# A change to a kernel

A Trainium2 kernel in Tile. Each change is traced through the code before it is run; then its result is given, and at the end why.

## The inputs

From the reference program:

~~~python
D_MODEL = 1024
BATCH = 1
SEQ = 256
DEPTH = 4
DEC_BATCH = 1
DEC_SEQ = 64
PAST_LEN = 256
CHUNK = 64
N_MIXERS = 3
N_RET = (DEPTH + 2) // 3
N_POOL = (DEPTH + 1) // 3
N_ATT = DEPTH // 3
D_FF = 2816
EPS = 1e-6
RET_HEADS = 4
RET_DK = D_MODEL // RET_HEADS
RET_DV = 2 * D_MODEL // RET_HEADS
ROPE_BASE = 10000.0
POOL_WINDOWS = (2, 4, 8, 16)
POOL_GROUPS = 4
POOL_GC = D_MODEL // POOL_GROUPS
POOL_BUF = 15
ATT_HEADS = 16
ATT_HD = D_MODEL // ATT_HEADS
LEFT_CHUNKS = 8
BAND_ROWS = LEFT_CHUNKS * CHUNK
REL_MIN = -(CHUNK - 1)
REL_MAX = 256
REL_SIZE = REL_MAX - REL_MIN + 1
NEG_INF = -1e30
kernel_name = 'hybrid_streaming_encoder_step'
F32 = jnp.float32
_drawn_inputs = setup_inputs
def setup_inputs(seed: int = 0) -> dict:
    key = jax.random.key(seed)
    ks = jax.random.split(key, 26)
    def nrm(k, shape, scale):
        return jax.random.normal(k, shape, F32) * scale
    wc = min(BAND_ROWS, PAST_LEN)
    d = D_MODEL
    return {
        'x_prompt': nrm(ks[0], (BATCH, SEQ, d), 1.0),
        'x_sample': nrm(ks[1], (DEC_BATCH, DEC_SEQ, d), 1.0),
        'c_prompt': nrm(ks[2], (BATCH, d), 1.0),
        'c_sample': nrm(ks[3], (DEC_BATCH, d), 1.0),
        'state_ret': nrm(ks[4], (N_RET, DEC_BATCH, RET_HEADS, RET_DK, RET_DV), 0.5),
        'state_pool': nrm(ks[5], (N_POOL, DEC_BATCH, POOL_BUF, d), 1.0),
        'cache_att_k': nrm(ks[6], (N_ATT, DEC_BATCH, wc, ATT_HEADS, ATT_HD), 1.0),
        'cache_att_v': nrm(ks[7], (N_ATT, DEC_BATCH, wc, ATT_HEADS, ATT_HD), 1.0),
        'norm_g': 1.0 + nrm(ks[8], (DEPTH, 3, d), 0.02),
        'ada_w': nrm(ks[9], (DEPTH, d, 9 * d), 0.5 * d ** -0.5),
        'ada_b': nrm(ks[10], (DEPTH, 9 * d), 0.02),
        'ffn1_w_in': nrm(ks[11], (DEPTH, d, 2 * D_FF), d ** -0.5),
        'ffn1_w_out': nrm(ks[12], (DEPTH, D_FF, d), D_FF ** -0.5),
        'ffn2_w_in': nrm(ks[13], (DEPTH, d, 2 * D_FF), d ** -0.5),
        'ffn2_w_out': nrm(ks[14], (DEPTH, D_FF, d), D_FF ** -0.5),
        'ret_w_in': nrm(ks[15], (N_RET, d, 6 * d), d ** -0.5),
        'ret_w_out': nrm(ks[16], (N_RET, 2 * d, d), (2 * d) ** -0.5),
        'ret_gn_g': 1.0 + nrm(ks[17], (N_RET, RET_HEADS, RET_DV), 0.02),
        'pool_w': nrm(ks[18], (N_POOL, POOL_GROUPS, POOL_GC, POOL_GC), POOL_GC ** -0.5),
        'pool_b': nrm(ks[19], (N_POOL, d), 0.02),
        'pool_scale': 1.0 + nrm(ks[20], (N_POOL, d), 0.02),
        'att_w_qkv': nrm(ks[21], (N_ATT, d, 3 * d), d ** -0.5),
        'att_w_o': nrm(ks[22], (N_ATT, d, d), d ** -0.5),
        'att_q_g': 1.0 + nrm(ks[23], (N_ATT, ATT_HD), 0.02),
        'att_k_g': 1.0 + nrm(ks[24], (N_ATT, ATT_HD), 0.02),
        'att_rel_bias': nrm(ks[25], (N_ATT, ATT_HEADS, REL_SIZE), 0.5),
    }
def setup_inputs(seed=0):
    import zlib
    import numpy as np
    out = dict(_drawn_inputs(seed))
    spreads = {}
    factors = {'cache_att_k': 2.8, 'ret_gn_g': 8.0, 'pool_b': 4.746, 'pool_scale': 8.0, 'att_q_g': 8.0}
    for name, (base, spread) in spreads.items():
        noise = np.random.default_rng([zlib.crc32(name.encode()), seed]).standard_normal(out[name].shape)
        drawn = base * np.exp(spread * noise) if base else spread * noise
        out[name] = __import__('jax').numpy.asarray(drawn.astype(out[name].dtype))
    for name, factor in factors.items():
        out[name] = (out[name] * factor).astype(out[name].dtype)
    return out
~~~

## The kernel

This version passes the check below. Parts that the changes do not touch are left out, as marked.

~~~python
import heapq
from collections import deque
from contextlib import ExitStack
import numpy as np
import concourse.bass as bass
import concourse.tile as tile
from concourse import mybir
from concourse._compat import with_exitstack
F32 = mybir.dt.float32
F32R = mybir.dt.float32r
I32 = mybir.dt.int32
AF = mybir.ActivationFunctionType
ALU = mybir.AluOpType
AX = mybir.AxisListType
PSUM = bass.MemoryType.PSUM
P = 128
D = 1024
KT = D // P
NP_, NS = 256, 64
NT = NP_ + NS
SEQS = ((0, NP_), (NP_, NT))
TOKT = ((0, 128), (128, 256), (256, 320))
FULLT = ((0, 128), (128, 256), (192, 320))
NB = NT + 2
NPOOL = NB + 16
XW, TW = 352, 336
DEPTH = 4
DFF = 2816
FT = DFF // P
EPS = 1e-6
RH, RDK, RDV = 4, 256, 512
WINDOWS = (2, 4, 8, 16)
NBUF = 15
NPAIR = 8
HD = 64
REL_MIN, REL_MAX = -63, 256
NEG = -1e30
GAMMA = [1.0 - 2.0 ** (-5.0 - h) for h in range(RH)]
SUBS = []
for _i in range(DEPTH):
    SUBS += [("ffn1", _i), (("ret", "pool", "att")[_i % 3], _i), ("ffn2", _i)]
PE_STEP = 1
ROOM_IN = {"ffn": 0.70, "poo": 0.0, "att": 0.0}
ROOM_NORM = 0.2
ROOM_OUT = {"ffn": 0.6, "ret": 0.5, "poo": 0.0, "att": 0.3}
ROOM_RET = (1, 0, 0, 0, 0, 0, 0, 0, 0, 1, 2, 0)
AHEAD = 3
NRAW, NTWIN, NWIDE = 6, 24, 2
NSPLIT = AHEAD + 1
NORMED_FROM, NORMED_STEP = 8, 2
STAT_AT, SPREAD_AT = 5, 8
RET_DELAYS = (7, 8, 8, 4, 5, 8, 13, 2, 18, 14, 2, 20)
ATT_DELAYS = (3, 6, 8, 10, 12, 13, 14, 15)
ATT_GAP, V_DELAY = 3, 5
RET_EARLY, ATT_EARLY = (9,), (4,)
ATT_LATE = 5
JOINT = tuple((m, kt, h) for kt in range(6) for m, h in ((0, (0, 1)), (1, (0, 1)), (2, (0,))))
JOINT += tuple((m, kt, h) for m, h in ((0, (0, 1)), (1, (0, 1)), (2, (0,))) for kt in (6, 7))
JOINT += tuple((2, kt, (1,)) for kt in range(KT))
def sub_tiles(kind, layer):
    j = layer // 3
    out = []
    if kind in ("ffn1", "ffn2"):
        wi, wo = kind + "_w_in", kind + "_w_out"
        joint = kind == "ffn2" and layer % 3 == 1
        steps = tuple((m, kt, (0, 1)) for m in range(3 if joint else 0, FT) for kt in range(KT))
        for m, kt, halves in (JOINT if joint else ()) + steps:
            out += [(wi, layer, kt, i * DFF + m * P) for i in halves]
        for m in range(KT):
            for kt in range(FT):
                out.append((wo, layer, kt, m * P))
    elif kind == "ret":
        for h in range(RH):
            for base, n, w in ((0, 2, RDK), (D, 2, RDK), (2 * D, 4, RDV), (4 * D, 4, RDV)):
                for m in range(n):
                    for kt in range(KT):
                        out.append(("ret_w_in", j, kt, base + h * w + m * P))
        out += [("ret_w_out", j, kt, m * P) for m, kt in out_order(4 * RH, RET_EARLY)]
    elif kind == "pool":
        for g in range(4):
            for kt in range(2):
                for m in range(2):
                    out.append(("pool_w", (j, g), kt, m * P))
    else:
        for hp, part in att_columns():
            for base in ((0, D), (2 * D,))[part]:
                for kt in range(KT):
                    out.append(("att_w_qkv", j, kt, base + hp * P))
        out += [("att_w_o", j, kt, m * P) for m, kt in out_order(NPAIR, ATT_EARLY)]
    return out
def out_order(nk, early):
    cuts = (0, *early, nk)
    out = [(m, kt) for a, b in zip(cuts, cuts[1:]) for m in range(4) for kt in range(a, b)]
    return out + [(m, kt) for m in range(4, KT) for kt in range(nk)]
def att_columns():
    out = [(0, 0), (1, 0), (0, 1), (1, 1)]
    for hp in range(2, NPAIR):
        out += [(hp, 0)] if hp >= ATT_LATE else [(hp, 0), (hp, 1)]
    return out + [(hp, 1) for hp in range(ATT_LATE, NPAIR)]
def chunk_starts(subs):
    starts, n = [], 0
    for kind, layer in subs:
        starts.append(n)
        n += len(sub_tiles(kind, layer)) // 8
    return starts, n
def ada_plan(subs):
    starts, total = chunk_starts(subs)
    due, room = {}, [0.0] * total
    for n, (kind, layer) in enumerate(subs):
        w_in = {"ffn1": 44, "ffn2": 44, "ret": 48, "att": 24, "pool": 0}[kind]
        size = len(sub_tiles(kind, layer)) // 8
        due[3 * n + 2] = starts[n] + w_in
        if n + 1 < len(subs):
            due[3 * n + 3] = starts[n] + max(w_in, size - 3)
            due[3 * n + 4] = starts[n] + w_in
        for c in range(size):
            if 3 <= c < size - 2:
                own = ROOM_IN if c < w_in else ROOM_OUT
                room[starts[n] + c] = ROOM_RET[c % 12] if kind == "ret" and c < w_in else own[kind[:3]]
                if kind[:3] == "ffn" and c < 2 * NORMED_FROM:
                    room[starts[n] + c] = ROOM_NORM
    order = sorted(due, key=lambda v: (due[v], v))
    got = np.concatenate([[0.0], np.cumsum(room)])
    plan = {}
    on_pe, done = [], 0
    for v in order:
        if got[due[v] - 2] >= done + KT:
            for t in range(KT):
                done += 1
                c = max(1, int(np.searchsorted(got, done - 1e-6)) - 1)
                plan.setdefault(c, []).append(("d", v, t))
        else:
            on_pe.append(v)
    at = 1.0
    for i, v in enumerate(on_pe):
        rest = min((due[u] - 2 - at) / (KT / PE_STEP * (k + 1)) for k, u in enumerate(on_pe[i:]))
        for kt in range(0, KT, PE_STEP):
            plan.setdefault(int(at), []).append(("a", v, kt))
            at += max(0.0, rest)
    return plan
def ada_layout(subs):
    return {v: what for todo in ada_plan(subs).values() for what, v, _ in todo} | {0: "a", 1: "a"}
class Consts:
    def __init__(self):
        self.at, self.parts, self.n = {}, [], 0
    def add(self, name, a):
        a = np.asarray(a, np.float32).reshape(P, -1)
        self.at[name] = (self.n, self.n + a.shape[1])
        self.parts.append(a)
        self.n += a.shape[1]
def constants():
    c = Consts()
    c.add("ident", np.eye(P))
    blk = np.zeros((P, 2))
    blk[:64, 0] = 1.0
    blk[64:, 1] = 1.0
    c.add("blk", blk)
    c.add("ones", np.ones((P, 1)))
    own = (np.arange(P) >= NP_ - NPOOL + P) & (np.arange(P) < NT - NPOOL + P)
    c.add("own", own)
    c.add("rest", ~own)
    return c
# ... lines 163 to 179 left out
def windows():
    out = np.zeros((P, 4, 448))
    for g, w in enumerate(WINDOWS):
        for i in range(NP_):
            for p in range(max(0, i - w + 1), i + 1):
                r, c = (p, i) if p < P else (p - P, 256 + i - P)
                out[r, g, c] = 1.0 / min(i + 1, w) - (p == i)
        first = P - NPOOL
        for i in range(NS):
            c = 384 + i
            for p in range(i - w + 1, i + 1):
                row = first + NP_ + p if p >= 0 else first + NB + NBUF + p
                out[row, g, c] = 1.0 / w - (p == i)
            out[first + NT + 1, g, c] = min(i + 1, w) / w - 1.0
    return out.astype(np.float32)
CONSTS, TABLES = constants(), tables()
class Stream:
    def __init__(self, k, subs):
        self.k, self.nc = k, k.nc
        self.plan = ada_plan(subs)
        _, self.total = chunk_starts(subs)
        self.units = [("a", 1, kt) for kt in range(KT)]
        self.units += [("a", 0, kt) for kt in range(6)] + [("m", 0)] + [("a", 0, kt) for kt in range(6, 8)]
# ... lines 203 to 215 left out
    def load(self):
        if self.next_load >= len(self.units):
            return
        u = self.units[self.next_load]
        self.next_load += 1
        t = self.k.raw.tile([P, 1024], F32, tag="raw", name="raw")
        src = self.k.wmain[u[1]] if u[0] == "m" else self.k.wada[u[1], u[2]]
        self.nc.sync.dma_start(out=t, in_=src)
        self.loaded.append((u, t))
    def take(self, u):
        got, t = self.loaded.popleft()
        assert got == u, (got, u)
        return t
    def split_hi(self, c):
        if c < self.total:
            t = self.take(("m", c))
            hi = self.k.split.tile([P, 1024], F32R, tag="hi", name="hi")
            self.nc.scalar.activation(out=hi, in_=t, func=AF.Copy)
            self.split_t[c] = [hi, t]
    def split_lo(self, c):
        if c < self.total:
            hi, t = self.split_t[c]
            lo = self.k.split.tile([P, 1024], F32R, tag="lo", name="lo")
            self.nc.vector.tensor_tensor(out=lo, in0=t, in1=hi.bitcast(F32), op=ALU.subtract)
            self.load()
            self.split_t[c][1] = lo
    def next_tile(self):
        return self.next_tiles(1)
# ... lines 244 to 259 left out
        hi, lo = self.split_t[self.chunk]
# ... lines 261 to 263 left out
class Kernel:
    def __init__(self, ctx, tc, a, subs):
        self.tc, self.nc, self.a = tc, tc.nc, a
        self.subs = subs
        self.wmain, self.wada = a["wmain"], a["wada"]
        self.now, self.queued, self.queue = 0, 0, []
        self.rx_at = 0
        self.unfinished = self.hid = None
        one = self.one = ctx.enter_context(tc.tile_pool(name="one", bufs=1))
        self.raw = ctx.enter_context(tc.tile_pool(name="raw", bufs=NRAW))
        self.split = ctx.enter_context(tc.tile_pool(name="split", bufs=NSPLIT))
        self.mod = ctx.enter_context(tc.tile_pool(name="mod", bufs=4))
        self.small = ctx.enter_context(tc.tile_pool(name="small", bufs=2))
        self.twin = ctx.enter_context(tc.tile_pool(name="twin", bufs=NTWIN))
        self.wide = ctx.enter_context(tc.tile_pool(name="wide", bufs=NWIDE))
        self.mm = ctx.enter_context(tc.tile_pool(name="mm", bufs=2, space=PSUM))
        self.wk = ctx.enter_context(tc.tile_pool(name="wk", bufs=3, space=PSUM))
        self.adap = ctx.enter_context(tc.tile_pool(name="adap", bufs=1, space=PSUM))
        def load(name, shape):
            t = one.tile(shape, F32, tag=name, name=name)
            self.nc.sync.dma_start(out=t, in_=a[name])
            return t
        nc = self.nc
        self.ct = load("ct", [P, KT, 2])
        self.stream = Stream(self, subs)
        self.x = load("xt", [P, KT, NT])
        self.norm_g = load("norm_gt", [P, 3 * DEPTH, KT, 1])
        self.ada_b = load("ada_bt", [P, 9 * DEPTH, KT, 1])
        cst = load("cst", [P, CONSTS.n])
        one.tile([P, 8], F32, tag="line", name="line")
        self.ident, self.blk, self.ones = cst[:, 0:P], cst[:, P:P + 2], cst[:, P + 2:P + 3]
        self.own, self.rest = cst[:, P + 3:P + 4], cst[:, P + 4:P + 5]
        def load_late():
            self.cb = load("cb", [P, 2, D])
            self.at(6, lambda: nc.scalar.activation(out=self.cb, in_=self.cb, func=AF.Silu))
            tab = load("tab", [P, TABLES.n])
            self.vecs = load("vecs", [P, 52])
            def const(name, *dims):
                lo, hi = TABLES.at[name]
                ap = tab[:, lo:hi]
                return ap.rearrange("p (a b) -> p a b", b=dims[1]) if dims else ap
            self.cos, self.sin = const("cos"), const("sin")
            self.dec, self.kdec = const("dec", RH, 256), const("kdec", RH, 3)
            self.qdec = const("qdec", RH, NS)
        self.load_late = load_late
        self.junk = one.tile([P, D], F32, tag="junk", name="junk")
        self.xh = one.tile([P, KT, XW], F32R, tag="xh", name="xh")
        self.xl = one.tile([P, KT, XW], F32R, tag="xl", name="xl")
        self.rx = one.tile([P, NPOOL], F32, tag="rx", name="rx")
        self.acc = one.tile([P, 384], F32, tag="acc", name="acc")
        self.cpad = one.tile([P, KT, 32], F32, tag="cpad", name="cpad")
# ... lines 315 to 319 left out
    def mm3(self, out, hi, lo, xh, xl, start, stop):
        t = self.nc.tensor
        t.matmul(out=out, lhsT=hi, rhs=xh, start=start, stop=False)
        t.matmul(out=out, lhsT=hi, rhs=xl, start=False, stop=False)
        t.matmul(out=out, lhsT=lo, rhs=xh, start=False, stop=stop)
    def keep_going(self, n):
        ps = self.wk.tile([P, 512], F32, tag="wk", name="idle")
        for _ in range(n):
            self.nc.tensor.matmul(out=ps[:, 0:NT], lhsT=self.xh[:, 0, 0:P], rhs=self.xl[:, 0, 0:NT], start=True, stop=True)
    def banks(self):
        return self.mm.tile([P, 2, 512], F32, tag="mm", name="mm")
    def pair(self):
        t = self.banks()
        return t[:, 0], t[:, 1], t
    def bank(self):
        return self.banks()[:, 0]
    def four_banks(self):
        t = (self.banks(), self.banks())
        return [t[i % 2][:, i // 2] for i in range(4)]
    def spare_bank(self):
        return self.adap.tile([P, 512], F32, tag="ada", name="spare")
    def twins(self, name, dt=F32, n=2):
        return self.twin.tile([P, n, TW], dt, tag="twin", name=name)
    def single(self, name):
        return self.wide.tile([P, NT], F32, tag="wide", name=name)
    def parts(self, src):
        t = self.twins("part", F32R)
        hi, lo = t[:, 0, 0:NT], t[:, 1, 0:NT]
        self.nc.scalar.activation(out=hi, in_=src, func=AF.Copy)
        self.nc.vector.tensor_tensor(out=lo, in0=src, in1=hi.bitcast(F32), op=ALU.subtract)
        return hi, lo
    def parts_later(self, src, done):
        t = self.twins("part", F32R)
        hi, lo = t[:, 0, 0:NT], t[:, 1, 0:NT]
        self.nc.scalar.activation(out=hi, in_=src, func=AF.Copy)
        def rest():
            self.nc.vector.tensor_tensor(out=lo, in0=src, in1=hi.bitcast(F32), op=ALU.subtract)
            done((hi, lo))
        self.at(1, rest)
    def rsqrt(self, m, n):
        v = self.nc.vector
        y = self.small.tile([P, n], F32, tag=f"y{n}", name="y")
        hm = self.small.tile([P, n], F32, tag=f"hm{n}", name="hm")
        t = self.small.tile([P, n], F32, tag=f"nt{n}", name="nt")
# ... lines 364 to 371 left out
    def at(self, delay, f):
        self.queued += 1
        heapq.heappush(self.queue, (self.now + delay, self.queued, f))
    def after_norm(self, delay, f):
        self.at(max(delay, self.rx_at - self.now), f)
    def tick(self):
        self.now += 1
        while self.queue and self.queue[0][0] <= self.now:
            heapq.heappop(self.queue)[2]()
    def flush(self):
        while self.queue:
            heapq.heappop(self.queue)[2]()
    def ada_pe(self, v, kts):
        nc = self.nc
        for kt in kts:
            if kt == 0:
                self.ada_ps = self.adap.tile([P, 512], F32, tag="ada", name="ada")[:, 0:256]
# ... lines 389 to 393 left out
        if kts[-1] == KT - 1:
            tr = self.small.tile([P, KT, 32], F32, tag="adat", name="adat", bufs=1)
            nc.vector.transpose(out=tr.rearrange("p t s -> p (t s)"), in_=self.ada_ps)
            o = self.mod.tile([P, KT, 2], F32, tag=f"mod{v % 3}", name="mod")
            self.ada_end(v, o, tr[:, :, 0:2])
    def ada_dve(self, v, i):
        nc = self.nc
        if i == 0:
            self.modv[v] = self.mod.tile([P, KT, 2], F32, tag=f"mod{v % 3}", name="mod")
        t = self.stream.take(("d", v, i))
        for s in range(2):
            nc.vector.scalar_tensor_tensor(out=self.junk, in0=t, scalar=1.0, in1=self.cb[:, s], op0=ALU.mult,
                                           op1=ALU.mult, accum_out=self.modv[v][:, i, s:s + 1])
        self.stream.load()
        if i == KT - 1:
            self.ada_end(v, self.modv[v], self.modv[v])
    def ada_end(self, v, o, src):
        tt = self.nc.vector
        n, what = divmod(v, 3)
        dims = [P, KT, 2]
        tt.tensor_tensor(out=o, in0=src, in1=self.ada_b[:, v].to_broadcast(dims), op=ALU.add)
        kind = self.subs[n][0]
        if what == 1:
            tt.scalar_tensor_tensor(out=o, in0=o, scalar=1.0, in1=self.norm_g[:, n].to_broadcast(dims),
                                    op0=ALU.add, op1=ALU.mult)
        elif what == 2 and kind in ("ffn1", "ffn2"):
            tt.tensor_scalar(out=o, in0=o, scalar1=0.5, scalar2=None, op0=ALU.mult)
        self.modv[v] = o
    def operand_hi(self, n, t):
        g = self.modv[3 * n + 1]
        for s, (b, e) in enumerate(SEQS):
            self.nc.scalar.activation(out=self.xh[:, t, b:e], in_=self.x[:, t, b:e], func=AF.Copy,
                                      scale=g[:, t, s:s + 1])
    def operand_lo(self, n, t):
        g = self.modv[3 * n + 1]
        for s, (b, e) in enumerate(SEQS):
            self.nc.vector.scalar_tensor_tensor(
                out=self.xl[:, t, b:e], in0=self.x[:, t, b:e], scalar=g[:, t, s:s + 1],
                in1=self.xh[:, t, b:e].bitcast(F32), op0=ALU.mult, op1=ALU.subtract)
    def square(self, t):
        sq = self.acc if t == 0 else self.single("sq")
        self.nc.scalar.activation(out=sq[:, 0:NT], in_=self.x[:, t, :], func=AF.Square)
        return sq
    def add_square(self, t, sq):
        if t:
            self.nc.vector.tensor_tensor(out=self.acc[:, 0:NT], in0=self.acc[:, 0:NT], in1=sq[:, 0:NT], op=ALU.add)
    def shift_columns(self, n):
        nc = self.nc
        b = self.modv[3 * n]
        nc.scalar.activation(out=self.xh[:, :, NT:NB], in_=b, func=AF.Copy)
        nc.vector.tensor_tensor(out=self.xl[:, :, NT:NB], in0=b, in1=self.xh[:, :, NT:NB].bitcast(F32), op=ALU.subtract)
    def rstd(self, cols):
        ps = self.wk.tile([P, 512], F32, tag="wk", name="stat")
        for k, (b, e) in enumerate(cols):
            self.nc.tensor.matmul(out=ps[:, k:k + 1], lhsT=self.acc[:, b:e], rhs=self.ones, start=True, stop=True)
        m = self.small.tile([P, 3], F32, tag="m3", name="m3")
        self.nc.vector.tensor_scalar(out=m, in0=ps[:, 0:3], scalar1=1.0 / D, scalar2=EPS, op0=ALU.mult, op1=ALU.add)
        return self.rsqrt(m, 3)
    def begin(self, stat_at=STAT_AT, spread_at=SPREAD_AT):
        nc = self.nc
        st = {}
        def stat():
            st["y"] = self.rstd(tuple((P * k, P * k + P) for k in range(3)))
        def spread():
            y = st["y"]
            ps = self.wk.tile([P, 512], F32, tag="wk", name="rps")
            for k, (b, e) in enumerate(TOKT):
                nc.tensor.matmul(out=ps[:, b:e], lhsT=y[:, k:k + 1].to_broadcast([P, P]), rhs=self.ident[:, 0:e - b],
                                 start=True, stop=True)
            nc.vector.tensor_copy(out=self.rx[:, 0:NT], in_=ps[:, 0:NT])
        self.at(stat_at, stat)
        self.at(spread_at, spread)
        self.rx_at = self.now + spread_at
    def residual(self, n, m, ps, gain=None):
        nc = self.nc
        pooled = gain is not None
        if not pooled:
            self.finish_operand()
        g = self.modv[3 * n + 2] if gain is None else gain
        for s, (b, e) in enumerate(SEQS):
            nc.vector.scalar_tensor_tensor(out=self.x[:, m, b:e], in0=ps[:, b:e], scalar=g[:, m, s:s + 1],
                                           in1=self.x[:, m, b:e], op0=ALU.mult, op1=ALU.add)
        if pooled:
            self.finish_operand()
        self.after_residual(n, m)
    def after_residual(self, n, m):
        if n + 1 == len(self.subs):
            self.nc.scalar.dma_start(out=self.a["yt"][:, m], in_=self.x[:, m])
            return
        self.operand_hi(n + 1, m)
        sq = self.square(m)
        def rest():
            self.operand_lo(n + 1, m)
            self.add_square(m, sq)
        self.unfinished = rest
        if m == KT - 1:
            self.finish_operand()
        else:
            self.at(1, self.finish_operand)
    def finish_operand(self):
        f, self.unfinished = self.unfinished, None
        if f is not None:
            f()
    def project(self, ps, ncol=NB):
        for kt in range(KT):
            hi, lo = self.stream.next_tile()
            self.mm3(ps[:, 0:ncol], hi, lo, self.xh[:, kt, 0:ncol], self.xl[:, kt, 0:ncol], kt == 0, kt == KT - 1)
    def normed(self, ps):
        n = ps.shape[1]
        t = self.twins("twin", n=n)
        self.nc.vector.tensor_tensor(out=t[:, :, 0:NB], in0=ps[:, :, 0:NB],
                                     in1=self.rx[:, None, 0:NB].to_broadcast([P, n, NB]), op=ALU.mult)
        return [t[:, i] for i in range(n)]
    def shifted(self, t, func=AF.Identity):
        for s, (b, e) in enumerate(SEQS):
            self.nc.scalar.activation(out=t[:, b:e], in_=t[:, b:e], func=func, bias=t[:, NT + s:NT + s + 1])
        return t
    def normed_operand(self, n, nh, nl):
        nc = self.nc
        g, b = self.modv[3 * n + 1], self.modv[3 * n]
        def high(kt):
            u = self.single("normed")
            nc.vector.tensor_tensor(out=u, in0=self.x[:, kt], in1=self.rx[:, 0:NT], op=ALU.mult)
            for s, (c0, c1) in enumerate(SEQS):
                nc.scalar.activation(out=u[:, c0:c1], in_=u[:, c0:c1], func=AF.Identity, scale=g[:, kt, s:s + 1],
                                     bias=b[:, kt, s:s + 1])
            nc.scalar.activation(out=nh[:, kt], in_=u, func=AF.Copy)
            self.at(1, lambda: nc.vector.tensor_tensor(out=nl[:, kt], in0=u, in1=nh[:, kt].bitcast(F32),
                                                       op=ALU.subtract))
        for kt in range(KT):
            self.after_norm(self.rx_at - self.now + 3 + NORMED_STEP * kt, lambda kt=kt: high(kt))
    def ffn_evac(self, ps, hid, normed=False):
        nc = self.nc
        def combine(g, u, out):
            nc.vector.tensor_tensor(out=out, in0=u, in1=g, op=ALU.mult)
            self.parts_later(out, hid.append)
        if normed:
            t = self.twins("twin")
            g, u = t[:, 0, 0:NT], t[:, 1, 0:NT]
            nc.scalar.activation(out=g, in_=ps[0][:, 0:NT], func=AF.Silu)
            self.at(1, lambda: combine(g, ps[1][:, 0:NT], u))
            return
        if ps[2] is not None:
            g, u = self.normed(ps[2])
        else:
            t = self.twins("twin")
            g, u = t[:, 0], t[:, 1]
            for z, b in zip((g, u), ps):
                nc.vector.tensor_tensor(out=z[:, 0:NB], in0=b[:, 0:NB], in1=self.rx[:, 0:NB], op=ALU.mult)
        self.shifted(g, AF.Silu)
        self.shifted(u)
        self.at(2, lambda: combine(g[:, 0:NT], u[:, 0:NT], u[:, 0:NT]))
    def ffn_step(self, ps, kt, halves=(0, 1), operand=None):
        xh, xl = (t[:, kt] for t in operand or (self.xh[:, :, 0:NB], self.xl[:, :, 0:NB]))
        for i in halves:
            hi, lo = self.stream.next_tile()
            self.mm3(ps[i][:, 0:xh.shape[1]], hi, lo, xh, xl, kt == 0, kt == KT - 1)
    def ffn_joint(self, before):
        hid = self.hid = []
        self.begin(9, 11)
        ps = [self.pair(), self.pair(), [self.spare_bank(), None, None]]
        for m, kt, halves in JOINT:
            if m == 0:
                for f in before.get(kt, ()):
                    f()
            if halves == (1,) and kt == 0:
                ps[m][1] = self.wk.tile([P, 512], F32, tag="wk", name="half")
            self.ffn_step(ps[m], kt, halves)
            if kt == KT - 1 and 1 in halves:
                self.after_norm(1, lambda m=m: self.ffn_evac(ps[m], hid))
    def ffn(self, n):
        with self.tc.tile_pool(name=f"ffn{n}", bufs=1) as fp:
            self.ffn_in(fp, n)
            self.ffn_out(n)
    def ffn_in(self, fp, n):
        hid, first = self.hid, 3
        if hid is None:
            hid = self.hid = []
            first = 0
            self.begin()
        operand = [fp.tile([P, KT, NT], F32R, tag=name, name=name) for name in ("nh", "nl")]
        self.normed_operand(n, *operand)
        for m in range(first, FT):
            ps = self.pair()
            normed = m >= NORMED_FROM
            for kt in range(KT):
                self.ffn_step(ps, kt, operand=operand if normed else None)
            self.after_norm(1, lambda ps=ps, normed=normed: self.ffn_evac(ps, hid, normed))
    def ffn_out(self, n):
        hid, self.hid = self.hid, None
        pool_next = n + 1 < len(self.subs) and self.subs[n + 1][0] == "pool"
        for m in range(KT):
            po = self.bank()
            for kt in range(FT):
                hi, lo = self.stream.next_tile()
                if m == KT - 1 and kt == 0:
                    if n + 1 < len(self.subs):
                        self.shift_columns(n + 1)
                if pool_next and m == 3 and kt == 0:
                    self.old_rows()
                if kt >= len(hid):
                    self.flush()
                h, l = hid[kt]
                self.mm3(po[:, 0:NT], hi, lo, h, l, kt == 0, kt == FT - 1)
            self.residual(n, m, po)
    def retention(self, n, layer):
        nc, a, j = self.nc, self.a, layer // 3
        with self.tc.tile_pool(name=f"ret{n}", bufs=2) as rp:
            y1 = [None] * (4 * RH)
            self.begin()
            for h in range(RH):
                self.retention_head(rp, j, h, y1)
            self.out_projection(n, 4 * RH, RET_EARLY, y1)
    def retention_head(self, rp, j, h, y1):
        nc, a = self.nc, self.a
        q, k, v, g, o, on = [], [], [], [], [], []
        vt = rp.tile([P, 3, RDV], F32, tag="vt", name="vt", bufs=1)
        kd = rp.tile([P, 3, RDK], F32, tag="kd", name="kd", bufs=1)
        sd = rp.tile([P, 448 + 2 * NS], F32, tag="sd", name="sd", bufs=1)
        mv = self.small.tile([P, 3, 2], F32, tag="mv", name="mv")
        def wk():
            return self.wk.tile([P, 512], F32, tag="wk", name="wk")
        def linear(ps, dst):
            dst += [self.shifted(t) for t in self.normed(ps)]
        def gated(ps):
            g.extend(self.shifted(t, AF.Silu) for t in self.normed(ps))
        def rotate(z):
            z0, z1 = (t[:, 0:NT] for t in z)
            r = self.twins("rot")
            r0, r1 = r[:, 0, 0:NT], r[:, 1, 0:NT]
            v_ = nc.vector.tensor_tensor
            v_(out=r0, in0=z0, in1=self.cos, op=ALU.mult)
            v_(out=r1, in0=z1, in1=self.sin, op=ALU.mult)
            v_(out=r0, in0=r0, in1=r1, op=ALU.subtract)
            v_(out=z0, in0=z0, in1=self.sin, op=ALU.mult)
            v_(out=z1, in0=z1, in1=self.cos, op=ALU.mult)
            v_(out=r1, in0=z0, in1=z1, op=ALU.add)
            z[:] = [r0, r1]
        def halves(t):
            return ((0, P, 0),) if t < 2 else ((NS, P, NS), (NS, P, 0))
        def k_rows(ts):
            ps = wk()
            for i, t in enumerate(ts):
                b, e = FULLT[t]
                for d in range(2):
                    nc.tensor.transpose(out=ps[:, 256 * i + P * d:256 * i + P * d + P], in_=k[d][:, b:e],
                                        identity=self.ident)
            for i, t in enumerate(ts):
                for b, e, o in halves(t):
                    nc.scalar.activation(out=kd[o:o + e - b, t, :], in_=ps[b:e, 256 * i:256 * i + 256], func=AF.Copy,
                                         scale=self.kdec[b:e, h, t:t + 1])
        def v_rows(t):
            b, e = FULLT[t]
            ps = wk()
            for i in range(4):
                nc.tensor.transpose(out=ps[:, P * i:P * i + P], in_=v[i][:, b:e], identity=self.ident)
            for b, e, o in halves(t):
                nc.scalar.activation(out=vt[o:o + e - b, t, :], in_=ps[b:e, :], func=AF.Copy)
        def scores():
            ps = wk()
# ... lines 654 to 665 left out
        def attend(t):
            ps = wk()
            pairs = (((sd[:, 0:128], vt[:, 0]),), ((sd[:, 128:256], vt[:, 0]), (sd[:, 256:384], vt[:, 1])),
                     ((sd[:, 384:512], s0[:, 0]), (sd[:, 448:576], s0[:, 1]), (sd[:, 320:448], vt[:, 2])))[t]
            for i, (w, x) in enumerate(pairs):
                nc.tensor.matmul(out=ps, lhsT=w, rhs=x, start=i == 0, stop=i == len(pairs) - 1)
            o.append(ps)
            st = self.small.tile([P, 6], F32, tag="bn", name="bn")
            nc.vector.bn_stats(out=st, in_=ps)
            nc.vector.bn_aggr(out=mv[:, t, :], in_=st)
        def group_norm():
            m = self.small.tile([P, 3], F32, tag="gnm", name="gnm")
            nc.vector.tensor_scalar(out=m, in0=mv[:, :, 1], scalar1=EPS, scalar2=None, op0=ALU.add)
            y = self.rsqrt(m, 3)
            nb = self.small.tile([P, 3], F32, tag="gnb", name="gnb")
            nc.vector.scalar_tensor_tensor(out=nb, in0=mv[:, :, 0], scalar=-1.0, in1=y, op0=ALU.mult, op1=ALU.mult)
            for t in range(3):
                u = rp.tile([P, RDV], F32, tag="on", name="on", bufs=3)
                nc.scalar.activation(out=u, in_=o[t], func=AF.Identity, scale=y[:, t:t + 1], bias=nb[:, t:t + 1])
                on.append(u)
        def gate(i):
            ps = wk()
            for t in (2, 0, 1):
                b, e = FULLT[t]
                nc.tensor.transpose(out=ps[:, b:e], in_=on[t][:, P * i:P * i + P], identity=self.ident)
            c = 16 * j + 4 * h + i
            y = self.single("y")
            nc.vector.scalar_tensor_tensor(out=y, in0=ps[:, 0:NT], scalar=self.vecs[:, c:c + 1], in1=g[i][:, 0:NT],
                                           op0=ALU.mult, op1=ALU.mult)
            y1[4 * h + i] = self.parts(y)
        def state_prompt(d):
            ps = wk()
            for t in range(2):
                nc.tensor.matmul(out=ps, lhsT=kd[:, t, P * d:P * d + P], rhs=vt[:, t], start=t == 0, stop=t == 1)
            st = rp.tile([P, RDV], F32, tag="st", name="st", bufs=2)
            nc.scalar.activation(out=st, in_=ps, func=AF.Copy)
            nc.gpsimd.dma_start(out=a["ret_p"][j, h, d], in_=st)
        def state_sample():
            ps = [wk(), wk()]
            for d in range(2):
                r = slice(NS * d, NS * d + NS)
                nc.tensor.matmul(out=ps[d], lhsT=kd[r, 2, P * d:P * d + P], rhs=vt[r, 2], start=True, stop=True)
            def store(d):
                st = rp.tile([P, RDV], F32, tag="st", name="st", bufs=2)
                nc.vector.scalar_tensor_tensor(out=st, in0=s0[:, d], scalar=float(GAMMA[h] ** 64), in1=ps[d],
                                               op0=ALU.mult, op1=ALU.add)
                nc.gpsimd.dma_start(out=a["ret_s"][j, h, d], in_=st)
            store(0)
            self.at(1, lambda: store(1))
        def columns(f):
            ps = self.banks()
            for i in range(2):
                self.project(ps[:, i])
            self.after_norm(1, lambda: f(ps))
        s0 = None
        def load_state():
            nonlocal s0
            s0 = rp.tile([P, 2, RDV], F32, tag="s0", name="s0", bufs=1)
            (nc.gpsimd if h else nc.sync).dma_start(out=s0, in_=a["s0"][j, h])
        self.at(12, load_state)
        for z in (q, k):
            columns(lambda ps, z=z: linear(ps, z))
            self.after_norm(1, lambda z=z: rotate(z))
        self.at(RET_DELAYS[0], lambda: k_rows((0, 1)))
        self.at(RET_DELAYS[1], scores)
        self.at(RET_DELAYS[2], lambda: k_rows((2,)))
        for _ in range(2):
            columns(lambda ps: linear(ps, v))
        for t in range(3):
            self.at(RET_DELAYS[3] + t, lambda t=t: v_rows(t))
            self.at(RET_DELAYS[4] + t, lambda t=t: attend(t))
        self.at(RET_DELAYS[5], group_norm)
        last = h == RH - 1
        for i in range(4):
            self.at(RET_DELAYS[6] + (1 if last else RET_DELAYS[7]) * i, lambda i=i: gate(i))
        for d in range(2):
            self.at(RET_DELAYS[8] + d if last else RET_DELAYS[9] + RET_DELAYS[10] * d, lambda d=d: state_prompt(d))
        self.at(RET_DELAYS[11], state_sample)
        for _ in range(2):
            columns(gated)
    def out_projection(self, n, nk, early, operands):
        ps = dict(enumerate(self.four_banks()))
        for i, (m, kt) in enumerate(out_order(nk, early)):
            hi, lo = self.stream.next_tile()
            if m == KT - 1 and kt == 0 and n + 1 < len(self.subs):
                self.shift_columns(n + 1)
            if operands[kt] is None:
                self.flush()
            if kt == 0 and m >= 4:
                ps[m] = self.spare_bank() if m == 4 else self.bank()
            h, l = operands[kt]
            self.mm3(ps[m][:, 0:NT], hi, lo, h, l, kt == 0, kt == nk - 1)
            if kt == nk - 1:
                self.residual(n, m, ps[m])
    def old_rows(self):
        nc = self.nc
        buf = self.single("buf")[:, 0:KT * 16].rearrange("p (a b) -> p a b", b=16)
        nc.gpsimd.dma_start(out=buf, in_=self.a["buf"])
        def split():
            nc.scalar.activation(out=self.xh[:, :, NB:NPOOL], in_=buf, func=AF.Copy)
            nc.vector.tensor_tensor(out=self.xl[:, :, NB:NPOOL], in0=buf,
                                    in1=self.xh[:, :, NB:NPOOL].bitcast(F32), op=ALU.subtract)
        self.at(3, split)
    def pooling(self, n, layer):
        nc, a = self.nc, self.a
        v = nc.vector
        cols = ((0, P), (P, 2 * P), (NPOOL - P, NPOOL))
        with self.tc.tile_pool(name=f"pool{n}", bufs=1) as pp:
            def one(name, shape):
                return pp.tile(shape, F32, tag=name, name=name)
            g, b = self.modv[3 * n + 1], self.modv[3 * n]
            win = one("win", [P, 4, 448])
            nc.gpsimd.dma_start(out=win, in_=a["win"])
            gain, add = one("gain", [P, KT, 2]), one("add", [P, KT, 2])
            rows = one("rows", [P, KT, 2, NBUF])
            for s, (_, e) in enumerate(SEQS):
                v.tensor_tensor(out=gain[:, :, s], in0=self.modv[3 * n + 2][:, :, s], in1=self.vecs[:, 40:48],
                                op=ALU.mult)
                v.tensor_tensor(out=add[:, :, s], in0=gain[:, :, s], in1=self.vecs[:, 32:40], op=ALU.mult)
                nc.scalar.activation(out=rows[:, :, s], in_=self.x[:, :, e - NBUF:e], func=AF.Copy)
            u = [one(f"u{t}", [P, D]) for t in range(3)]
            four = self.four_banks()
            ps = {(0, 0): four[0], (1, 0): four[2], (0, 1): four[1], (1, 1): four[3]}
            for q in range(2):
                ps[2, q] = self.wk.tile([P, 512], F32, tag="wk", name="pm")
# ... lines 791 to 805 left out
            for t in range(3):
                nc.scalar.activation(out=u[t][:, 0:512], in_=ps[t, 0], func=AF.Copy, scale=y[:, t:t + 1])
            for t in range(3):
                v.tensor_scalar(out=u[t][:, 512:D], in0=ps[t, 1], scalar1=y[:, t:t + 1], scalar2=None, op0=ALU.mult)
            if n + 1 < len(self.subs):
                self.shift_columns(n + 1)
            def mix(m):
                po = self.wk.tile([P, 512], F32, tag="wk", name="pw")
                for t, (w0, w1, b0, b1) in enumerate(((0, 256, 0, 256), (256, 384, 128, 256), (384, 448, 256, 320))):
                    nc.tensor.matmul(out=po[:, b0:b1], lhsT=u[t][:, P * m:P * m + P], rhs=win[:, m // 2, w0:w1],
                                     start=t != 1, stop=t != 0)
                self.residual(n, m, po, gain)
            cuts = (0, 3, 5, 7, KT)
            self.ffn_joint({kt: [lambda m=m: mix(m) for m in range(b, e)]
                            for kt, (b, e) in enumerate(zip(cuts, cuts[1:]))})
            rp = self.wk.tile([P, 512], F32, tag="wk", name="rps")
            for t, (c0, c1) in enumerate(TOKT):
# ... lines 823 to 832 left out
    def attention(self, n, layer):
        nc, a = self.nc, self.a
        with self.tc.tile_pool(name=f"att{n}", bufs=2) as ap:
            o1 = [None] * NPAIR
            self.chain = 0
            self.begin()
            pairs = [self.attention_pair(ap, hp, o1) for hp in range(NPAIR)]
            for hp, part in att_columns():
                pairs[hp][part]()
            self.out_projection(n, NPAIR, ATT_EARLY, o1)
    def attention_pair(self, ap, hp, o1):
# ... lines 844 to 847 left out
        def start():
            nonlocal fb, fs, ck, cv, vt, pr, pt
            fb = ap.tile([P, 2, 384], F32, tag="fb", name="fb")
            nc.gpsimd.dma_start(out=fb, in_=a["fb"][:, hp])
            nc.gpsimd.memset(fb[0:64, :, 320:384], NEG)
            fs = ap.tile([P, 384], F32, tag="fs", name="fs")
# ... lines 854 to 856 left out
            ck = ap.tile([P, NP_], F32, tag="ck", name="ck")
            nc.gpsimd.dma_start(out=ck, in_=a["ckt"][:, hp])
            vt = ap.tile([P, 3, P], F32, tag="vt", name="vt")
            pr = ap.tile([P, 1152], F32, tag="pr", name="pr")
            pt = [pr[:, 384 * e:384 * e + 384] for e in range(3)]
        def old_values():
            nonlocal cv
            cv = ap.tile([P, 2, P], F32, tag="cv", name="cv")
            nc.gpsimd.dma_start(out=cv, in_=a["cv"][:, :, P * hp:P * hp + P])
        def wk():
            return self.wk.tile([P, 512], F32, tag="wk", name="wk")
        def linear(ps, names):
            sq = self.twins("sq") if names == "qk" else None
            for i, (t, name) in enumerate(zip(self.normed(ps), names)):
                z[name] = self.shifted(t)[:, 0:NT]
                if name == "v":
                    nc.gpsimd.dma_start(out=a["v_o"][hp], in_=z[name])
                else:
                    z[name + "2"] = sq[:, i]
                    nc.scalar.activation(out=z[name + "2"][:, 0:NT], in_=z[name], func=AF.Square)
        def stats():
            ps = wk()
            for t, (b, e) in enumerate(TOKT):
                for i, s in enumerate(("q2", "k2")):
                    c = 6 * i + 2 * t
                    for o in ((0,) if e - b == P else (0, 64)):
                        nc.tensor.matmul(out=ps[o:o + e - b, c:c + 2], lhsT=z[s][:, b:e], rhs=self.blk,
                                         start=True, stop=True)
            m = self.small.tile([P, 12], F32, tag="m12", name="m12")
            ts(out=m, in0=ps[:, 0:12], scalar1=1.0 / HD, scalar2=EPS, op0=ALU.mult, op1=ALU.add)
            y = z["y"] = self.rsqrt(m, 12)
            rq = z["rq"] = self.small.tile([P, 6], F32, tag="rq", name="rq")
            ts(out=rq, in0=y[:, 0:6], scalar1=HD ** -0.5, scalar2=None, op0=ALU.mult)
        def v_rows():
            ps = wk()
            for t, (b, e) in enumerate(FULLT):
                nc.tensor.transpose(out=ps[:, P * t:P * t + P], in_=z["v"][:, b:e], identity=self.ident)
            nc.scalar.activation(out=vt.rearrange("p a b -> p (a b)"), in_=ps[:, 0:384], func=AF.Copy)
            meet()
        def keys():
# ... lines 897 to 910 left out
        def softmax(parts):
            n = len(parts)
            nm = self.small.tile([P, n], F32, tag=f"nm{n}", name="nm")
            sm = self.small.tile([P, n], F32, tag=f"sm{n}", name="sm")
            for i, p in enumerate(parts):
                nc.vector.tensor_reduce(out=nm[:, i:i + 1], in_=p, axis=AX.X, op=ALU.max, negate=True)
                nc.scalar.activation(out=p, in_=p, func=AF.Exp, bias=nm[:, i:i + 1], accum_out=sm[:, i:i + 1])
            def divide():
                nc.vector.reciprocal(out=sm, in_=sm)
                for i, p in enumerate(parts):
                    ts(out=p, in0=p, scalar1=sm[:, i:i + 1], scalar2=None, op0=ALU.mult)
            self.at(1, divide)
        def scored(out, ps, rq, bias):
            nc.vector.scalar_tensor_tensor(out=out, in0=ps, scalar=rq, in1=bias, op0=ALU.mult, op1=ALU.add)
# ... lines 925 to 938 left out
        def sample_scores():
            ps = wk()
            q, k = z["q"], z["kq"]
            for b, f, old in ((0, 256, ck), (256, 384, k[:, 192:320])):
                for e in range(2):
                    r = slice(64 * e, 64 * e + 64)
                    nc.tensor.matmul(out=ps[r, b:f], lhsT=q[r, 256:320], rhs=old[r], start=True, stop=True)
            p = pr[:, 768:1152]
            for e in range(2):
                r = slice(64 * e, 64 * e + 64)
                scored(p[r], ps[r, 0:384], z["rq"][r, 4 + e:5 + e], fs[r])
            softmax([p])
        def turn(e):
            ps = wk()
            for i in range(3):
                c = 384 * e + P * i
                nc.tensor.transpose(out=ps[:, P * i:P * i + P], in_=pr[:, c:c + P], identity=self.ident)
            nc.scalar.activation(out=pt[e], in_=ps[:, 0:384], func=AF.Copy)
        def values():
            ps = wk()
            steps = []
            for e in range(2):
                r = slice(64 * e, 64 * e + 64)
                s = pt[2].rearrange("p (t x) -> p t x", t=3)[:, :, r]
                steps.append((((0, 128), vt[:, 0, r], pt[e][:, 0:128], True, True),
# ... lines 964 to 967 left out
                              ((256, 320), vt[:, 2, r], s[:, 2], False, True)))
            for pair in zip(*steps):
                for e, ((b, f), w, x, first, final) in enumerate(pair):
                    nc.tensor.matmul(out=ps[64 * e:64 * e + 64, b:f], lhsT=w, rhs=x, start=first, stop=final)
            o1[hp] = self.parts(ps[:, 0:NT])
        def meet():
            z["met"] = z.get("met", 0) + 1
            if z["met"] == 2:
                self.at(1, values)
        def columns(names):
            ps = self.banks()[:, 0:len(names)]
            for i in range(len(names)):
                self.project(ps[:, i])
            self.after_norm(1, lambda: linear(ps, names))
        def first():
            start()
            columns("qk")
            self.chain = max(self.now, self.rx_at - 1, self.chain + ATT_GAP)
            turns = [lambda e=e: turn(e) for e in range(3)]
            steps = (stats, keys, prompt_scores, sample_scores, *turns, meet)
            self.at(self.chain - self.now + 6, old_values)
            for delay, f in zip(ATT_DELAYS, steps):
                self.at(self.chain - self.now + delay, f)
        def second():
            columns("v")
            self.at(V_DELAY, v_rows)
        return first, second
def build(ctx, tc, a, subs=SUBS):
    k = Kernel(ctx, tc, a, subs)
    nc = k.nc
# ... lines 998 to 1017 left out
    for n, (kind, layer) in enumerate(subs):
        if kind in ("ffn1", "ffn2"):
# ... lines 1020 to 1026 left out
@with_exitstack
def kernel_body(ctx, tc, a, subs=SUBS):
    with tc.manual_schedule():
        build(ctx, tc, a, subs)
def feature_major(v, n):
    return np.ascontiguousarray(np.asarray(v).reshape(n, KT, P).transpose(2, 0, 1))
def lay_out(inputs, subs=SUBS):
    i = {k: np.asarray(v) for k, v in inputs.items()}
    f = np.float32
    tiles = [t for kind, layer in subs for t in sub_tiles(kind, layer)]
    wmain = np.empty((len(tiles) // 8, P, 8, P), f)
    for n, (w, j, kt, col) in enumerate(tiles):
# ... lines 1039 to 1056 left out
    vecs = np.concatenate([
# ... lines 1058 to 1060 left out
        np.tile(qg, 2)[:, None], np.tile(kg, 2)[:, None], np.tile(qg, 2)[:, None], np.tile(kg, 2)[:, None],
# ... lines 1062 to 1080 left out
OUTS = {
# ... lines 1082 to 1088 left out
def kernel(**inputs):
# ... lines 1090 to 1093 left out
    for name, v in lay_out(inputs).items():
        v = np.ascontiguousarray(v, dtype=np.float32)
        arrays[f"in_{name}"] = v
        a[name] = nc.dram_tensor(f"in_{name}", v.shape, F32, kind="ExternalInput").ap()
    for name, shape in OUTS.items():
        a[name] = nc.dram_tensor(f"out_{name}", shape, F32, kind="ExternalOutput").ap()
# ... lines 1100 to 1113 left out
~~~

## The check

Each version is built for the chip and then run in the instruction-level simulator with its race detector on. The run must end, and the outputs must be finite and agree with the reference within bounds. A version can fail by a data race, a semaphore race, a deadlock, NaN or inf, wrong values, a read of memory that it has not written, or a refusal by the build. The simulator fills memory that was never written with NaN and refuses most reads of bytes that still belong to an earlier tile. Tile gives a tile its slot at its first write; tiles of one tag take their slots in the order in which the code first writes them, while other ready work may be reordered; a deadlock over slots is found when the kernel is built. The race detector takes semaphore waits and drains, with what follows from them, as order. Queue order serves between TensorE's matmuls and transposes, except in the row-tile case below; on another engine it does not order a compute instruction's write after an earlier compute instruction's read, whatever the distance. It also counts as data races, when nothing orders them, two engines on one PSUM bank and 32-partition quadrant, reads included; two matmuls from different row tiles of one tiling mode into one bank and quadrant; and two Pool instructions in which different Q7 cores both read or both write the same 16 partitions, the cores being counted from each operand's start partition. A wait on an engine's compute instruction covers its earlier compute instructions. Most reads of SBUF or PSUM bytes last written under another tensor's name are refused, padding included.

## Change 1, to the kernel above

~~~diff
--- before.py
+++ after.py
@@ -40,9 +40,9 @@
 for _i in range(DEPTH):
     SUBS += [("ffn1", _i), (("ret", "pool", "att")[_i % 3], _i), ("ffn2", _i)]
 PE_STEP = 1
-ROOM_IN = {"ffn": 0.70, "poo": 0.0, "att": 0.0}
-ROOM_NORM = 0.2
-ROOM_OUT = {"ffn": 0.6, "ret": 0.5, "poo": 0.0, "att": 0.3}
+ROOM_IN = {"ffn": 0.72, "poo": 0.0, "att": 0.0}
+ROOM_NORM = 0.23
+ROOM_OUT = {"ffn": 0.6, "ret": 0.5, "poo": 0.0, "att": 0.0}
 ROOM_RET = (1, 0, 0, 0, 0, 0, 0, 0, 0, 1, 2, 0)
 AHEAD = 3
 NRAW, NTWIN, NWIDE = 6, 24, 2
@@ -52,6 +52,7 @@
 RET_DELAYS = (7, 8, 8, 4, 5, 8, 13, 2, 18, 14, 2, 20)
 ATT_DELAYS = (3, 6, 8, 10, 12, 13, 14, 15)
 ATT_GAP, V_DELAY = 3, 5
+SHIFT_AT = 5
 RET_EARLY, ATT_EARLY = (9,), (4,)
 ATT_LATE = 5
 JOINT = tuple((m, kt, h) for kt in range(6) for m, h in ((0, (0, 1)), (1, (0, 1)), (2, (0,))))
@@ -90,8 +91,8 @@
     return out
 def out_order(nk, early):
     cuts = (0, *early, nk)
-    out = [(m, kt) for a, b in zip(cuts, cuts[1:]) for m in range(4) for kt in range(a, b)]
-    return out + [(m, kt) for m in range(4, KT) for kt in range(nk)]
+    out = [(m, kt) for a, b in zip(cuts, cuts[1:]) for m in range(5) for kt in range(a, b)]
+    return out + [(m, kt) for m in range(5, KT) for kt in range(nk)]
 def att_columns():
     out = [(0, 0), (1, 0), (0, 1), (1, 1)]
     for hp in range(2, NPAIR):
@@ -111,14 +112,16 @@
         size = len(sub_tiles(kind, layer)) // 8
         due[3 * n + 2] = starts[n] + w_in
         if n + 1 < len(subs):
-            due[3 * n + 3] = starts[n] + max(w_in, size - 3)
+            ahead = 3 if kind in ("ffn1", "ffn2") else (size - w_in) * (KT - SHIFT_AT) // KT
+            due[3 * n + 3] = starts[n] + max(w_in, size - ahead)
             due[3 * n + 4] = starts[n] + w_in
         for c in range(size):
             if 3 <= c < size - 2:
                 own = ROOM_IN if c < w_in else ROOM_OUT
                 room[starts[n] + c] = ROOM_RET[c % 12] if kind == "ret" and c < w_in else own[kind[:3]]
                 if kind[:3] == "ffn" and c < 2 * NORMED_FROM:
-                    room[starts[n] + c] = ROOM_NORM
+                    joint = n and subs[n - 1][0] == "pool"
+                    room[starts[n] + c] = 0.0 if n == 0 and c < 6 else 0.05 if joint else ROOM_NORM
     order = sorted(due, key=lambda v: (due[v], v))
     got = np.concatenate([[0.0], np.cumsum(room)])
     plan = {}
@@ -295,7 +298,7 @@
         self.own, self.rest = cst[:, P + 3:P + 4], cst[:, P + 4:P + 5]
         def load_late():
             self.cb = load("cb", [P, 2, D])
-            self.at(6, lambda: nc.scalar.activation(out=self.cb, in_=self.cb, func=AF.Silu))
+            self.at(10, lambda: nc.scalar.activation(out=self.cb, in_=self.cb, func=AF.Silu))
             tab = load("tab", [P, TABLES.n])
             self.vecs = load("vecs", [P, 52])
             def const(name, *dims):
@@ -466,15 +469,11 @@
         self.rx_at = self.now + spread_at
     def residual(self, n, m, ps, gain=None):
         nc = self.nc
-        pooled = gain is not None
-        if not pooled:
-            self.finish_operand()
         g = self.modv[3 * n + 2] if gain is None else gain
         for s, (b, e) in enumerate(SEQS):
             nc.vector.scalar_tensor_tensor(out=self.x[:, m, b:e], in0=ps[:, b:e], scalar=g[:, m, s:s + 1],
                                            in1=self.x[:, m, b:e], op0=ALU.mult, op1=ALU.add)
-        if pooled:
-            self.finish_operand()
+        self.finish_operand()
         self.after_residual(n, m)
     def after_residual(self, n, m):
         if n + 1 == len(self.subs):
@@ -518,8 +517,8 @@
                 nc.scalar.activation(out=u[:, c0:c1], in_=u[:, c0:c1], func=AF.Identity, scale=g[:, kt, s:s + 1],
                                      bias=b[:, kt, s:s + 1])
             nc.scalar.activation(out=nh[:, kt], in_=u, func=AF.Copy)
-            self.at(1, lambda: nc.vector.tensor_tensor(out=nl[:, kt], in0=u, in1=nh[:, kt].bitcast(F32),
-                                                       op=ALU.subtract))
+            self.at(NORMED_STEP, lambda: nc.vector.tensor_tensor(out=nl[:, kt], in0=u, in1=nh[:, kt].bitcast(F32),
+                                                                 op=ALU.subtract))
         for kt in range(KT):
             self.after_norm(self.rx_at - self.now + 3 + NORMED_STEP * kt, lambda kt=kt: high(kt))
     def ffn_evac(self, ps, hid, normed=False):
@@ -744,15 +743,15 @@
         for _ in range(2):
             columns(gated)
     def out_projection(self, n, nk, early, operands):
-        ps = dict(enumerate(self.four_banks()))
+        ps = dict(enumerate((*self.four_banks(), self.spare_bank())))
         for i, (m, kt) in enumerate(out_order(nk, early)):
             hi, lo = self.stream.next_tile()
-            if m == KT - 1 and kt == 0 and n + 1 < len(self.subs):
+            if m == SHIFT_AT and kt == 0 and n + 1 < len(self.subs):
                 self.shift_columns(n + 1)
             if operands[kt] is None:
                 self.flush()
-            if kt == 0 and m >= 4:
-                ps[m] = self.spare_bank() if m == 4 else self.bank()
+            if kt == 0 and m >= 5:
+                ps[m] = self.bank()
             h, l = operands[kt]
             self.mm3(ps[m][:, 0:NT], hi, lo, h, l, kt == 0, kt == nk - 1)
             if kt == nk - 1:
~~~

### Trace

1. The diff, hunk by hunk.
   - `ROOM_IN`, `ROOM_NORM` and `ROOM_OUT["att"]` change, which alters `ada_plan`.
   - `SHIFT_AT = 5` is a new constant.
   - `out_order` interleaves five output columns, which reorders `wmain` tiles.
   - `ada_plan`: `due[3n+3]` uses `ahead`; room is 0.0 for `n == 0 and c < 6`, and 0.05 after pool.
   - The Silu of `cb` is delayed from 6 to 10.
   - `residual` runs `finish_operand` after the x update (tags `wide`, `acc`, `xl`).
   - `normed_operand` writes `nl` after `NORMED_STEP` = 2 instead of 1 (tag `wide`, 2 slots).
   - `out_projection` takes `spare_bank()` (tag `ada`, 1 slot) at the start, shifts at m = 5, and uses `bank()` from m = 5.

2. Tile order. `lay_out` walks `sub_tiles`, which calls `out_order`, and `out_projection` walks the same function. Retention: 5·9 + 5·7 + 3·16 = 128 tiles, 16 chunks. Attention: 5·4 + 5·4 + 3·8 = 64, 8 chunks. Every (m, kt) appears once, kt rises within each m, and start and stop remain kt 0 and kt nk−1. Weights and reader agree.

3. Can the spare bank deadlock against `ada_pe`, which holds the same single slot over several chunks? That depends on which v go to `on_pe`. Starts are 0, 66, 130, 196, 262, 264, 330, 396, 428, 494, 560, 624. Room totals: first ffn 10·0.23 + 28·0.72 + 20·0.6 = 34.46; other ffn 35.15; after pool 32.81; retention 15 + 14·0.5 = 22; pool and attention 0.
   - v2 and v4 are due at 44: got[42] = 21.02 against 16. v3 is due at 63: 32.66 against 24.
   - v5 and v7, due 114: 47.46 against 40. v6, due 66 + 58 = 124: 53.46 against 48.
   - v8 and v10: 78.17 against 64. v9: 89.81 against 72.
   - v11 and v13: 113.32 against 88. v12: 124.96 against 96. v14, v16, v15: 126.76 against 104, 112, 120.
   - v17, v19: 146.13 against 136. v18: 157.77 against 144. v20, v22, v21: at most 168 needed, 181.28 and 192.92 held.
   - v23, v25, v24: 194.72 against 176, 184, 192. This is the tightest, and it holds.
   - v26 to v30: 216.43 against 208, 228.07 against 216, 251.58 against 232, 263.22 against 240.
   - v32, v34: 278.02 against 256. v33: 284.02 against 264. v35: above 308 against 272.

   So `on_pe` is empty. Only v = 1 and v = 0 use the PE, in the opening units before chunk 0 is finished. The `ada` slot is then used only by spare banks, one per sublayer, each ending with a residual. No cycle.

4. PSUM within `out_projection`. Banks: mm 2·2, wk 3, ada 1 = 8. Columns 0 to 3 take t0 and t1, column 4 the spare. Each open accumulation has a bank of its own, so the `first_mm` clearing of a whole bank per quadrant, as the Trainium skill's PSUM page has it, touches no neighbour. Column 5 takes a new mm tile once m = 0 and m = 2 have had their residual, which the code issues right after kt = nk−1. Column 6 waits for t1, column 7 for one of those two. All releases precede in code order.

5. Is `modv[3(n+1)]` ready at m == 5? That tile is index 80 of retention, chunk 48 + 10 = 58, and index 40 of attention, chunk 24 + 5 = 29. `ahead` gives 16·3//8 = 6 → 64 − 6 = 58, and 8·3//8 = 3 → 29. Equal. The last DVE unit lands at c ≤ due − 3. For pool, `ahead` is 0, so due[15] = 264; the work is still done by c ≤ 261, ahead of the shift in `pooling`. `shift_columns` writes only xh/xl columns 320:322, which `operand_hi` and the operands of `out_projection` do not share. The `mod` tags have four slots each; v26 at the end of sublayer 6 replaces v14, long used.

6. Does the first `ada_dve` read `cb` before the Silu is issued? Room is zero below c = 6, then 0.23: got[10] = 0.92, got[11] = 1.15, so the first unit is at c = 10. The Silu fires at delay 10. The tick sites (`next_tiles`) and the call of `load_late` (`build`) are left out. The size of a tick can be bounded from printed code: `high(7)` of `normed_operand` fires at rx_at + 17 = 25 ticks in a plain ffn, whereas m = 8 is at chunk 16 and reads kt = 7 before chunk 18. With one tick per chunk the version before would read `nh` unwritten, so ticks are finer, consistent with two per chunk. Ten ticks are then about chunk 5, earlier than c = 10, provided `load_late` is called near the start.

7. `nl` delayed by 2. `high(0)` at T pushes lo0 at T+2; `high(1)` at T+2 has a smaller queue number and runs first. Code order: u0, u1, lo0, u2, lo1, and so on. At most two `wide` tiles live, and u2's slot waits for lo0, which stands before it. That fits `NWIDE = 2` exactly. Could a third `wide` tile enter? `sq` belongs to residuals: in the plain ffn these come after chunk 44; in the joint ffn the last mix is at kt 3, whereas high(0) is at rx_at + 3. Retention's `y` is not in an ffn.
   - Last write: plain, 8 + 3 + 14 + 2 = 27 ticks, first use at about 32. Joint, 11 + 3 + 14 + 2 = 30, with 6 + 10 chunks, about 32 ticks, before m = 8. Both precede it.

8. `residual`. The old closure reads x, xh, acc and sq of m − 1; the new x update writes column m. Swapping them shares no bytes, and `square(m)` still comes after `add_square(m−1)`, so the `wide` slots are used in the same order. On the last m, `finish_operand` runs again in `after_residual`. Semaphores are Tile's own.

9. Flush points: with five interleaved columns the second phase, kt ≥ 9 or ≥ 4, starts later (45 tiles instead of 36, 20 instead of 16), so queued gates and values are likelier to be issued already; `operands[kt] is None` still guards. No SBUF tile is added.

10. Weighing. Nothing followed to a failure. The riskiest new access is the spare bank held across the whole interleave, closed by the empty `on_pe` list (`if got[due[v] - 2] >= done + KT` true for every v). Next is the Silu of `cb` ahead of `ada_dve` at c = 10, which rests partly on unseen tick lines and would give wrong values if inverted. The forecast is a pass.

Verdict before the run: it passes the check (chance of passing: 82 in 100).

### Result

The version passed the check. It also gave the right result on a Trainium2 chip.

## Why change 1 passed

A near version deadlocked:

~~~text
DeadlockException: Deadlock detected!
Tile spare_5113 (needed by I-5313, InstMatmult from kernel.py::325) is waiting for a slot of tag 'ada' of pool 'adap' (bufs=1); all of that tag's slots are held by ada_369.
Tile hi_5325 (needed by I-5326, InstActivation from kernel.py::236) is waiting for a slot of tag 'hi' (without tag= or offset=, a tile's tag is its name) of pool 'split' (bufs=4); all of that tag's slots are held by hi_5155, hi_5185, hi_5237, hi_5285.
[cut]
~~~

From that version to this one:

~~~diff
--- before.py
+++ after.py
@@ -41,6 +41,6 @@
     SUBS += [("ffn1", _i), (("ret", "pool", "att")[_i % 3], _i), ("ffn2", _i)]
 PE_STEP = 1
-ROOM_IN = {"ffn": 0.70, "poo": 0.0, "att": 0.0}
-ROOM_NORM = 0.2
+ROOM_IN = {"ffn": 0.72, "poo": 0.0, "att": 0.0}
+ROOM_NORM = 0.23
 ROOM_OUT = {"ffn": 0.6, "ret": 0.5, "poo": 0.0, "att": 0.0}
 ROOM_RET = (1, 0, 0, 0, 0, 0, 0, 0, 0, 1, 2, 0)
@@ -122,5 +122,5 @@
                 if kind[:3] == "ffn" and c < 2 * NORMED_FROM:
                     joint = n and subs[n - 1][0] == "pool"
-                    room[starts[n] + c] = 0.0 if c < 6 or joint else ROOM_NORM
+                    room[starts[n] + c] = 0.0 if n == 0 and c < 6 else 0.05 if joint else ROOM_NORM
     order = sorted(due, key=lambda v: (due[v], v))
     got = np.concatenate([[0.0], np.cumsum(room)])
~~~

The riskiest place is the single `ada` slot. `out_projection` now takes `self.spare_bank()` at its start, and an `ada_pe` vector holds the same slot from kt 0 to 7. After the opening units they cannot meet if `ada_plan` leaves `on_pe` empty, which `if got[due[v] - 2] >= done + KT` decides.

In the near version the ffn room is 10·0.2 + 28·0.70 + 20·0.6 = 33.6, or 31.6 after pool. Before attention that gives 33.6 + 22 + 33.6 + 33.6 + 31.6 + 33.6 = 188.0. Attention adds 0. v23 and v25 need 176 and 184, but v24 needs 192 and falls to `on_pe`.

There `rest` is (425 − 2 − 1)/8 = 52.75, so v24 opens at chunk 1 and its last step is near chunk 370. The first `out_projection` starts at chunk 66 + 48 = 114. The message fits: the spare waits for `ada`, held by `ada_369`, and the `hi` slots then fill. That `ada_369` is v24 is likely; the message does not name the vector.

Here 0.72, 0.23 and 0.05 give 194.72 ≥ 192, so `on_pe` is empty. The slot rule is the message's; the budget is the code's.

The trace in hindsight. Step 3 decided it: it named the `ada` slot, ran the whole budget and marked v23, v25, v24 as the tightest. Recounted, 194.72 against 192 leaves 2.72, the smallest margin in the plan.

One clause of step 3 is false: the spare banks are not one per sublayer, each ending with a residual. Only `out_projection` and `ffn_joint` take one, and the one in `ffn_joint` ends with `ffn_evac`. That read is queued long before the next spare, so the conclusion of step 3 stands.

The opening PE units in step 3 rest partly on left-out lines of `build`. The tick rate and the call of `load_late` in step 6, and the "about 32" ticks in step 7, are estimates over the left-out `next_tiles` and the left-out lines of `build`. The pass settles these for the simulator, and the correct chip run agrees: `cb` is ready before the first `ada_dve`, and `nl` before its first use. The two `wide` slots also suffice.

To carry over. When a change makes a one-slot PSUM tile live across a whole phase, run the planner that decides who else takes that slot to its last entry: here a shortfall of 4 units at one vector meant a deadlock.
